# A change to a kernel

A Trainium2 kernel in raw Bass. Each change is traced through the code before it is run; then its result is given, and at the end why.

## The inputs

From the reference program:

~~~python
D_MODEL = 1024
BATCH = 1
SEQ = 512
DEPTH = 1
DEC_BATCH = 8
DEC_SEQ = 8
PAST_LEN = 1024
PAGE_SIZE = 128
HEAD_DIM = 64
N_HEADS = D_MODEL // (2 * HEAD_DIM)
N_KV_HEADS = N_HEADS // 2
KV_GROUP = N_HEADS // N_KV_HEADS
ATTN_WIDTH = N_HEADS * HEAD_DIM
KV_WIDTH = N_KV_HEADS * HEAD_DIM
N_IDX_HEADS = 8
IDX_DIM = 64
TOPK_MAX = 256
Q_BLOCK = 128
ROPE_THETA = 10000.0
POOL_WINDOWS = (2, 4, 8, 16)
N_POOL_GROUPS = len(POOL_WINDOWS)
POOL_WIDTH = D_MODEL // 2
POOL_GROUP = POOL_WIDTH // N_POOL_GROUPS
POOL_HIST = max(POOL_WINDOWS) - 1
N_GROUPS = 4
EXPERTS_PER_GROUP = 8
N_EXPERTS = N_GROUPS * EXPERTS_PER_GROUP
TOP_K = 2
D_EXPERT = D_MODEL // 2
MOE_BLOCK = 128
RMS_EPS = 1e-6
SEGMENTS = (ATTN_WIDTH, KV_WIDTH, KV_WIDTH, N_IDX_HEADS * IDX_DIM, IDX_DIM, N_IDX_HEADS,
            POOL_WIDTH, D_MODEL, D_MODEL)
PROJ_WIDTH = sum(SEGMENTS)
kernel_name = 'dsa_pool_gated_hmoe_step'
~~~

The reference program's inputs, by name, type and shape:

~~~text
x_prompt: float32 [1, 512, 1024]
x_sample: float32 [8, 8, 1024]
cache_k: float32 [1, 80, 128, 4, 64]
cache_v: float32 [1, 80, 128, 4, 64]
cache_idx_k: float32 [1, 80, 128, 64]
state_pool: float32 [1, 8, 15, 512]
page_table: int32 [8, 8]
attn_norm_g: float32 [1, 1024]
w_in: float32 [1, 1024, 4168]
w_pool: float32 [1, 4, 128, 128]
pool_scale: float32 [1, 512]
w_branch_attn: float32 [1, 512, 1024]
w_branch_pool: float32 [1, 512, 1024]
w_out: float32 [1, 1024, 1024]
ffn_norm_g: float32 [1, 1024]
w_router_group: float32 [1, 1024, 4]
b_router_group: float32 [1, 4]
w_router_expert: float32 [1, 1024, 32]
b_router_expert: float32 [1, 32]
w_exp_gate: float32 [1, 32, 1024, 512]
w_exp_up: float32 [1, 32, 1024, 512]
w_exp_down: float32 [1, 32, 512, 1024]
final_norm_g: float32 [1024]
~~~

## The kernel

This version passes the check below. Parts that the changes do not touch are left out, as marked.

~~~python
import numpy as np
from contextlib import ExitStack
import concourse.bass as bass
from concourse import mybir
F32 = mybir.dt.float32
BF16 = mybir.dt.bfloat16
I32 = mybir.dt.int32
ALU = mybir.AluOpType
ACT = mybir.ActivationFunctionType
AX = mybir.AxisListType.X
P = 128
D = 1024
KD = D // P
SEQ, DB, DS = 512, 8, 8
NS = DB * DS
NT = SEQ + NS
PAST, PAGE = 1024, 128
NPAGE = PAST // PAGE
NPHYS = DB * NPAGE * 5 // 4
LS = PAST + DS
HD, NH, NKV, NI = 64, 8, 4, 8
HALF = HD // 2
TILES = 5
PT_TILES = SEQ // P
# ... lines 25 to 39 left out
NEG = 1e30
LOW = -3e38
SCALE = HD ** -0.5
# ... lines 43 to 48 stand in the diff
def split_rows(i, n):
    return rows_of(i) == 64 and n == 512
def constants():
# ... lines 52 to 95 left out
    where, at = {}, 0
    for name, a in parts.items():
        where[name] = (at, a.shape[1])
        at += a.shape[1]
    return where, np.concatenate([np.asarray(a, np.float32) for a in parts.values()], axis=1)
def program(nc, consts, where, x_prompt, x_sample, cache_k, cache_v, cache_idx_k, state_pool, page_table,
# ... lines 102 to 114 left out
    ni_rows = token_rows(ni_prompt, ni_sample, "d")
    GR = P // NPAGE
    RP = PAGE // GR
    k_groups = cache_k[0].rearrange("n (g r) h d -> (n g) (r h d)", g=GR)
    v_groups = cache_v[0].rearrange("n (g r) h d -> (n g) (r h d)", g=GR)
    i_groups = cache_idx_k[0].rearrange("n (g r) d -> (n g) (r d)", g=GR)
    w_in_v = w_in[0].rearrange("(k p) n -> p k n", p=P)
    ctx = ExitStack()
    with ctx:
        AW = 53200
        arena = ctx.enter_context(nc.sbuf_tensor("arena", [P, AW], F32))
        psum = ctx.enter_context(nc.psum_tensor("psum", [P, 8 * 512], F32))
# ... lines 127 to 130 left out
        def at(off, *dims, rows=P):
            n = int(np.prod(dims))
            assert off + n <= AW, (off, dims)
            v = arena[0:rows, off:off + n]
            if len(dims) == 2:
                return v.rearrange("p (a b) -> p a b", b=dims[1])
            if len(dims) == 3:
                return v.rearrange("p (a b c) -> p a b c", b=dims[1], c=dims[2])
            return v
        def const(name, rows=P):
            o, n = where[name]
            return arena[0:rows, o:o + n]
        def bank(b, n=512, rows=slice(0, P), at0=0):
            return psum[rows, b * 512 + at0:b * 512 + at0 + n]
        cst_w = sum(n for _, n in where.values())
# ... lines 146 to 160 stand in the diff
        ss1, rt1, rstd1 = stats[:, 20:25], stats[:, 25:30], stats[:, 30:35]
        ss2, rt2, rstd2 = stats[:, 35:40], stats[:, 40:45], stats[:, 45:50]
        ss3, rt3, rstd3 = stats[:, 50:55], stats[:, 55:60], stats[:, 20:25]
# ... lines 164 to 166 left out
        kiT2 = at(o, NT); o += NT
# ... lines 168 to 170 left out
        wiS = at(o, TILES, NI); o += TILES * NI
        w2T = at(o, NS, rows=NI); o += NS
        expand_b = arena[0:NS, o:o + 256].bitcast(BF16); o += 256
# ... lines 174 to 183 stand in the diff
        msk = arena[0:NS, o:o + LS // 2].bitcast(BF16); o += LS // 2
        QZ = o
        qT = at(o, 4, SEQ)
        idxk = at(o, DB, RP * HD)
# ... lines 188 to 196 left out
        ZB = o
# ... lines 198 to 211 left out
        xin = [at(ZB + i * D, D) for i in range(TILES)]
        qiT = [at(o + s * 512, 4, P) for s in range(2)]; o += 1024
        qS = at(o, DB, 64); o += 512
        kst = at(o, 2, 512); o += 1024
# ... lines 216 to 225 stand in the diff
        kb = at(ZB, 2, RP * 256)
        vb = at(ZB + 4096, 2, RP * 256)
        kTb = [at(ZB + 8192, 2, LS), kTb1]
        vnew = at(KIR, DB, 256, rows=DS)
        BANDS, GAR = where["bandcur"][0], KIR + 2048
        assert where["causal"][0] >= BANDS + 4 * NT and GAR + 4 * NT <= MP
        sgA = [at(BANDS + k * NT, NT) for k in range(4)] + [at(GAR + k * NT, NT) for k in range(4)]
        gb_raw = [at(ZB - 2 * NT + k * NT, NT) for k in range(2)] + [at(MP, NT)] + [at(QZ + k * NT, NT) for k in range(4)]
        assert NT <= 5 * P
        pgi = at(XNT - 80, 8).bitcast(I32)
        gidx = at(XNT - 72, 8).bitcast(I32)
# ... lines 237 to 292 left out
        ident = const("ident")
        tab3 = {n: const(n).rearrange("p (t c) -> p t c", c=HALF) for n in ("cos", "nsin", "sin")}
        band = {n: const(n).rearrange("p (g c) -> p g c", g=NG)
                for n in ("bandcur", "bandprev", "bandfirst", "bandnew", "bandhist")}
# ... lines 297 to 304 stand in the diff
            lg_done ml_done mx_done ex_done pn_done pv_done ot_ev mask_s ebf_ready
            sl_done smx_done sex_done srec_done spv_done son_done sot_done sot_ev knew_ev att_all
            g_done raw_ev gs_done gate_ev br_ev m_done h_done h_add sq2 rt2 rs2 xs2_r x2t x2e xn2_r r_done r_add
# ... lines 308 to 314 left out
        s_idx = sem("idxpage_in")
        s_kin = [sem(f"kpage_in{b}") for b in range(2)]
        s_vin = [sem(f"vpage_in{b}") for b in range(2)]
        s_xst = [sem(f"xn2_stored{s}") for s in range(2)]
        M = [{n: sem(f"{n}{s}") for n in
# ... lines 320 to 343 stand in the diff
        for n, (kind, _) in enumerate(JOBS):
            if kind == "k":
                stored[n % 2] += 16
            STORED_AT.append(stored[n % 2])
        def stores_done(eng):
            eng.wait_ge(S["ki_out"], 16 * TILES)
# ... lines 350 to 355 left out
        def _(sp):
            c0 = where["lane"][0] + 1
# ... lines 358 to 371 stand in the diff
                s, what = n % 2, RING_LOADS[n]
                if isinstance(what, tuple):
                    c = slice(512 * what[1], 512 * what[1] + 512)
                    heads = w_branch_attn[0].rearrange("(r g j d) n -> g d r j n", r=2, g=2, j=2)
                    for g in range(2):
                        for r in range(2):
                            sp.dma_start(ring[s][64 * g:64 * g + 64, 2 * r:2 * r + 2, :], heads[g, :, r, :, c]).then_inc(s_ring[s], 16)
                    sp.dma_start(ring[s][:, 4:8, :], w_branch_pool[0].rearrange("(k p) n -> p k n", p=P)[:, :, c]).then_inc(s_ring[s], 16)
# ... lines 380 to 403 stand in the diff
            with nc.allow_non_contiguous_dma(reason="router weights and rows for all partitions"):
                sp.dma_start(g2row, ffn_norm_g.to_broadcast([P, D])).then_inc(S["late_in"], 16)
                sp.dma_start(fgrow, final_norm_g.unsqueeze(0).to_broadcast([P, D])).then_inc(S["late_in"], 16)
                sp.dma_start(rbias[:, 0:EG], b_router_group.to_broadcast([P, EG])).then_inc(S["late_in"], 16)
                sp.dma_start(rbias[:, EG:], b_router_expert.to_broadcast([P, NE])).then_inc(S["late_in"], 16)
                sp.wait_ge(S["wr_zero"], 1)
                sp.dma_start(wr[:, :, 0:EG], w_router_group[0].rearrange("(k p) n -> p k n", p=P)).then_inc(S["late_in"], 16)
                sp.dma_start(wr[:, :, EG:EG + NE], w_router_expert[0].rearrange("(k p) n -> p k n", p=P)).then_inc(S["late_in"], 16)
# ... lines 412 to 416 left out
            def load_expert(i, s, first=False, gate=True, up=True):
# ... lines 418 to 423 left out
                if up:
                    sp.dma_start(flat(wu[s]), u_v[bass.ds(e, 1), :, :].squeeze(0)).then_inc(m["wu_in"], 16)
                if not first:
# ... lines 427 to 437 stand in the diff
            sp.wait_ge(s_xst[0], 48)
            sp.wait_ge(s_xst[1], 32)
# ... lines 440 to 480 left out
        def _(pe):
            jn, tn = [0], [0]
            def j_bank():
                if jn[0] >= 2:
                    pe.wait_ge(S["je"], jn[0] - 1)
                jn[0] += 1
                return 2 + (jn[0] - 1) % 2
            def t_bank():
                if tn[0] >= 2:
                    pe.wait_ge(S["te"], tn[0] - 1)
                tn[0] += 1
                return (tn[0] - 1) % 2
            def project(i, w, n, late=None):
                r = rows_of(i)
                b = j_bank()
                for k in range(KD):
                    if late and k == KD - 2:
                        late()
                    lhs = xnT[:, k, i * P:i * P + r]
                    if split_rows(i, n):
                        for half in range(2):
                            last = pe.matmul(bank(b, n // 2, slice(64 * half, 64 * half + 64)), lhs, w[:, k, n // 2 * half:n // 2 * half + n // 2],
                                             start=(k == 0), stop=(k == KD - 1))
                    else:
                        last = pe.matmul(bank(b, n, slice(0, r)), lhs, w[:, k, 0:n], start=(k == 0), stop=(k == KD - 1))
# ... lines 506 to 550 stand in the diff
                for k in range(NI // 2):
                    u = j * (NI // 2) + k
                    if k == 0:
                        pe.wait_ge(S["te"], tn[0])
                    if u >= 2:
                        pe.wait_ge(S["rl_ready"], u - 1)
                    for a in range(2):
# ... lines 558 to 571 stand in the diff
            pe.wait_ge(S["const2_in"], 16)
            pe.matmul(bank(6, NS), const("headrep", NI), w2T, start=True, stop=True).then_inc(S["wi_done"], 1)
            pe.wait_ge(S["je"], jn[0])
            pe.wait_ge(S["wl_ready"], 1)
            def turn_pages(bp):
                for b2 in range(2):
# ... lines 578 to 580 left out
                    last.then_inc(S["tp"], 1)
            pe.wait_ge(s_idx, 16 * DB)
            turn_pages(0)
            for bp in range(DB // 2):
# ... lines 585 to 587 left out
                for b2 in range(2):
                    for par in range(2):
                        rows = slice(64 * par, 64 * par + 64)
# ... lines 591 to 659 left out
            for u in range(U + 2):
                if u < U:
# ... lines 662 to 666 left out
                    for a in range(2):
                        rows = slice(64 * a, 64 * a + 64)
# ... lines 669 to 696 left out
            for bp in range(DB // 2):
# ... lines 698 to 735 left out
                for r in range(RP):
                    for b2 in range(2):
                        rows = slice(64 * b2, 64 * b2 + 64)
                        pe.matmul(bank(7, 256, rows), probsT[:, r, rows], vb[:, b2, r * 256:(r + 1) * 256],
                                  start=(r == 0), stop=False)
                for b2 in range(2):
                    rows = slice(64 * b2, 64 * b2 + 64)
# ... lines 743 to 765 left out
            for p3 in range(3):
# ... lines 767 to 769 left out
                for m in range((EARLY - 24) // 2 if p3 == 0 else 0, 4):
                    for hh in range(2):
                        tc = slice(HN * hh, HN * hh + HN)
                        if p3 == 0:
# ... lines 774 to 776 left out
                            last.then_inc(S["g_done"], 1)
                            g_evac("gate_ev")
                        else:
                            for br, src in enumerate((attnT, poT)):
# ... lines 781 to 783 left out
                                last.then_inc(S["g_done"], 1)
                                g_evac("br_ev")
            ring_ready(R_OUT)
            pe.wait_ge(S["m_done"], KD * 2)
            pe.wait_ge(S["late_in"], 96)
            def out_proj(i, half):
                if i >= 2 and half == 0:
                    pe.wait_ge(S["h_add"], i - 1)
# ... lines 792 to 802 stand in the diff
            def turn_2(i):
                r = rows_of(i)
                pe.wait_ge(S["h_add"], i + 1)
                for half in range(2):
# ... lines 807 to 809 left out
                    for k in range(4):
                        kk = 4 * half + k
# ... lines 812 to 839 left out
            for i in range(TILES + 1):
                for j in range(min(i, TILES - 1) + 1):
                    lhs = trib if j == i else oneb
# ... lines 843 to 849 left out
            def turn_x(m, s, n):
                pe.wait_ge(m["xg_in"], 16 * (n + 1))
                pe.sem_inc(S["passed"], 1)
                for k in range(KD):
                    last = pe.transpose(bank(0, CAP, at0=k * CAP), xg[s][:, k:KD * (P - 1) + k + 1:KD], ident[0:CAP, 0:CAP])
                last.then_inc(m["xt_done"], 1)
# ... lines 856 to 920 left out
        def _(act):
            tn = [0]
            def turned(*copies):
                tn[0] += 1
                act.wait_ge(S["tp"], tn[0])
                b = (tn[0] - 1) % 2
# ... lines 927 to 958 stand in the diff
                if job >= 2:
                    act.wait_ge(S["rope_done"], job - 1)
                b = 2 + (jnum - 1) % 2
                i = JOBS[job][1]
                if split_rows(i, 512):
                    act.copy(raw[job % 2][0:r, 0:256], bank(b, 256, slice(0, r)))
                    dst = vnat[0:r, i, :] if JOBS[job][0] == "k" else raw[job % 2][0:r, 256:512]
                    last = act.copy(dst, bank(b, 256, slice(r, 2 * r)))
                else:
                    last = act.copy(raw[job % 2][0:r, 0:n], bank(b, n, slice(0, r)))
# ... lines 969 to 983 stand in the diff
                    act.wait_ge(S["is_done"], u + 1)
                    if u >= 2:
                        act.wait_ge(S["acc_done"], 2 * (u - 1))
# ... lines 987 to 992 stand in the diff
            for bp in range(DB // 2):
                act.wait_ge(S["ss_done"], bp + 1)
                if bp:
                    act.wait_ge(S["sw_done"], bp)
                act.activation(rls, psum[:, 4 * 512:4 * 512 + LS], ACT.Relu).then_inc(S["ss_relu"], 1)
# ... lines 998 to 1000 left out
            act.wait_ge(S["sw_done"], DB // 2)
            natural = sc_s[:, 0:PAST].rearrange("q (p r) -> q r p", r=RP)
            for par in range(2):
                act.copy(natural[:, par::2, :], bank(2 + par, 512, slice(0, NS)).rearrange("q (r p) -> q r p", p=P)).then_inc(S["acc_ev"], 1)
            act.copy(sc_s[:, PAST:LS], bank(7, DS, slice(0, NS))).then_inc(S["acc_ev"], 1)
            def q_turned(i):
                if i < PT_TILES:
                    turned((qT[:, :, i * P:(i + 1) * P], lambda b: bank(b).rearrange("p (k t) -> p k t", t=P)))
                else:
                    copies = []
                    for pr in range(2):
                        for g in range(2):
                            out = qs[64 * g:64 * g + 64, :, pr, 16 * g:16 * g + 16].rearrange("p b (j q) -> p b j q", q=DS)
                            copies.append((out, lambda b, g=g, pr=pr: bank(b, 512, slice(64 * g, 64 * g + 64)).rearrange(
                                "p (h b q) -> p b h q", b=DB, q=DS)[:, :, 4 * pr + 2 * g:4 * pr + 2 * g + 2, :]))
# ... lines 1016 to 1037 stand in the diff
                else:
                    act.copy(unat[0:r, i, :], bank(b, 512, slice(0, r))).then_inc(S["je"], 1)
                if i == 0:
                    k_turned(PT_TILES)
            for i in range(TILES):
                r = rows_of(i)
                act.wait_ge(S["dt_done"], i + 1)
                act.copy(dT[:, :, i * P:i * P + r], bank(4 + i % 2).rearrange("p (g t) -> p g t", t=P)[:, :, 0:r]).then_inc(S["dt_ev"], 1)
            for g in range(NG):
                act.wait_ge(S["po_done"], g + 1)
                act.activation(poT[:, g, 0:SEQ], bank(6 + g % 2), ACT.Copy, scale=pscale[:, g:g + 1])
                act.activation(poT[:, g, SEQ:NT], bank(4 + g % 2, NS), ACT.Copy, scale=pscale[:, g:g + 1]).then_inc(S["po_ev"], 1)
            for n in range(PRE):
                act.wait_ge(S["g_done"], n + 1)
                act.copy(sgA[n // 2][:, HN * (n % 2):HN * (n % 2) + HN], bank(2 + n % 2, HN)).then_inc(S["raw_ev"], 1)
            units = [(i, k) for i in range(PT_TILES) for k in range(NH // 2)]
            U = len(units)
            for u in range(U + 2):
                if u < U:
                    L = P * (units[u][0] + 1)
                    act.wait_ge(S["mx_done"], u + 1)
                    for a in range(2):
                        c = slice(2 * (u % 2) + a, 2 * (u % 2) + a + 1)
                        last = act.activation(prob[u % 2][:, a, 0:L], prob[u % 2][:, a, 0:L], ACT.Exp, bias=nmax[:, c], scale=SCALE,
                                              accum_out=esum[:, c])
# ... lines 1063 to 1155 left out
            for i in range(TILES):
# ... lines 1157 to 1161 left out
                act.activation(psum[0:r, b:b + D], resid[0:r, i, :], ACT.Square, accum_out=ss3[0:r, i:i + 1]).then_inc(S["sq3"], 1)
                act.wait_ge(S["sq3"], i + 1)
                act.activation(rt3[0:r, i:i + 1], ss3[0:r, i:i + 1], ACT.Sqrt, bias=eps[0:r], scale=1.0 / D).then_inc(S["rt3"], 1)
        @block.vector
        def _(dve):
            chain = [0]
            def link(ins):
                chain[0] += 1
                ins.then_inc(S["dvc"], 1)
                dve.wait_ge(S["dvc"], chain[0])
# ... lines 1172 to 1194 stand in the diff
                i = QI_ORDER[j]
                L = P * (i + 1)
                for h in range(NI):
# ... lines 1198 to 1200 left out
                    if h == 0:
                        dve.tensor_scalar(score[i], rl[u % 2][:, a, 0:L], w, None, ALU.mult).then_inc(S["acc_done"], 1)
                    else:
                        dve.wait_ge(S["acc_done"], 2 * u + a)
                        dve.scalar_tensor_tensor(score[i], rl[u % 2][:, a, 0:L], w, score[i], ALU.mult, ALU.add).then_inc(S["acc_done"], 1)
            dve.wait_ge(S["wi_done"], 1)
            dve.tensor_tensor(wl, dmask, bank(6, NS).unsqueeze(1).to_broadcast([P, DB // 2, NS]), ALU.mult).then_inc(S["wl_ready"], 1)
            dve.wait_ge(S["zero_st"], 16)
            mx8, thr, ngt = cols[:, 16:24], cols[:, 23:24], cols[:, 24:25]
            def select(sc, L, k, rows, write_mask):
                w, gt, eq, rk = (a[0:rows, 0:L] for a in (work, gtm, eqm, rnk))
                m8, th, n = mx8[0:rows], thr[0:rows], ngt[0:rows]
                src = sc
                for rnd in range(k // 8):
                    link(dve.max(m8, src))
                    if rnd < k // 8 - 1:
                        link(dve.match_replace(w, m8, src, LOW))
                        src = w
# ... lines 1219 to 1274 left out
            for bp in range(DB // 2):
# ... lines 1276 to 1285 left out
                turned = bank(3, 2 * P).rearrange("p (k b h q) -> p k b h q", k=2, b=2, h=NH)
# ... lines 1287 to 1429 left out
            def final(i):
                r = rows_of(i)
                dve.wait_ge(S["rt3"], i + 1)
                dve.reciprocal(rstd3[0:r, i:i + 1], rt3[0:r, i:i + 1]).then_inc(S["rs3"], 1)
                dve.wait_ge(S["rs3"], i + 1)
                dve.scalar_tensor_tensor(yout[i][0:r, :], resid[0:r, i, :], rstd3[0:r, i:i + 1], fgrow[0:r, :], ALU.mult, ALU.mult).then_inc(S["fin_ready"], 1)
# ... lines 1436 to 1444 left out
        def _(pool):
            chain = [0]
            def link(ins):
                chain[0] += 1
                ins.then_inc(S["plc"], 1)
# ... lines 1450 to 1463 stand in the diff
                b = rtmp[1][0:r, 0:heads * HD].rearrange("p (h a c) -> p h a c", a=2, c=HALF)
                full = [r, heads, HALF]
                def t(name):
                    return tab3[name][0:r, i, :].unsqueeze(1).to_broadcast(full)
                for half in range(2):
# ... lines 1469 to 1517 stand in the diff
            pool.wait_ge(S["u_out"], 32)
            for bp in range(DB // 2):
                if bp:
                    pool.wait_ge(S["tp"], T0 + 32 + 11 * (bp - 1) + 8)
# ... lines 1522 to 1609 left out
OUTS = ((1, SEQ, D), (DB, DS, D), (1, 1, SEQ, NKV, HD), (1, 1, SEQ, NKV, HD), (1, 1, SEQ, HD), (1, 1, HIST, UW),
        (1, DB, DS, NKV, HD), (1, DB, DS, NKV, HD), (1, DB, DS, HD), (1, DB, HIST, UW))
def kernel(**inputs):
# ... lines 1613 to 1615 left out
    where, consts = constants()
# ... lines 1617 to 1620 left out
    outs = [nc.dram_tensor(f"out_{i}", s, F32, kind="ExternalOutput").ap() for i, s in enumerate(OUTS)]
# ... lines 1622 to 1624 left out
~~~

## The check

Each version is built for the chip and then run in the instruction-level simulator with its race detector on. The run must end, and the outputs must be finite and agree with the reference within bounds. A version can fail by a data race, a semaphore race, a deadlock, NaN or inf, wrong values, a read of memory that it has not written, or a refusal by the build. The simulator fills memory that was never written with NaN and refuses most reads of bytes that still belong to an earlier tile. The race detector takes semaphore waits and drains, with what follows from them, as order. Queue order serves between TensorE's matmuls and transposes, except in the row-tile case below; on another engine it does not order a compute instruction's write after an earlier compute instruction's read, whatever the distance. It also counts as data races, when nothing orders them, two engines on one PSUM bank and 32-partition quadrant, reads included; two matmuls from different row tiles of one tiling mode into one bank and quadrant; and two Pool instructions in which different Q7 cores both read or both write the same 16 partitions, the cores being counted from each operand's start partition. A wait on an engine's compute instruction covers its earlier compute instructions. Most reads of SBUF or PSUM bytes last written under another tensor's name are refused, padding included.

## Change 1, to the kernel above

~~~diff
--- before.py
+++ after.py
@@ -43,6 +43,8 @@
 EPS = 1e-6
 C_Q, C_K, C_QI, C_KI, C_U, C_GA, C_GB = 0, 512, 1024, 1536, 1608, 2120, 3144
 KIW = HD + NI
+QIW = NI * HD + KIW
+QIH = QIW // 2
 HN = NT // 2
 def rows_of(i):
     return P if i < PT_TILES else NS
@@ -146,15 +148,17 @@
         XNT = 4160
         ATT = XNT + KD * NT
         POT = ATT + 4 * NT
-        RING = POT + 4 * NT
+        RING = max(POT + 4 * NT, ATT + KD * QIW)
         SLOT = KD * 512
         SMALL = RING + 2 * SLOT
         assert cst_w <= XNT - 80
         xnT = at(XNT, KD, NT)
         attnT = at(ATT, 4, NT)
         poT = at(POT, 4, NT)
+        wqi = at(ATT, KD, QIW)
         ring = [at(RING + s * SLOT, KD, 512) for s in range(2)]
         stats = at(XNT - 64, 64)
+        grow = at(SMALL, P, rows=20)
         gain1 = stats[:, 0:8]
         gain2 = stats[:, 8:16]
         pscale = stats[:, 16:20]
@@ -174,10 +178,9 @@
         cols = at(o, 40); o += 40
         KIR = o
         kir = at(o, TILES, P); o += TILES * P
-        kiraw = at(o, TILES, HD); o += TILES * HD
-        raw = [at(o + s * 512, 512) for s in range(2)]; o += 1024
+        raw = [at(o + s * 576, 576) for s in range(2)]; o += 1152
         roped = [at(o + s * 1024, 1024) for s in range(2)]; o += 2048
-        rtmp = [at(o + s * 512, 512) for s in range(2)]; o += 1024
+        rtmp = [at(o + s * 576, 576) for s in range(2)]; o += 1152
         MP = o
         maskp = {i: at(MP + P * (i * (i + 1) // 2 - 1), P * (i + 1)) for i in range(1, PT_TILES)}
         o += P * 9
@@ -216,10 +219,10 @@
         rls = at(o, LS); o += LS
         wl = at(o, DB // 2, NS); o += DB // 2 * NS
         rl = [at(o + s * 1024, 2, 512) for s in range(2)]; o += 2048
-        xs = [at(o + s * D, D) for s in range(2)]
+        squares = at(o, D)
+        diag = [at(o + D + s * P, P) for s in range(2)]
         unat = at(o, TILES, UW)
         o += 2560
-        kiww = at(o, KD, KIW); o += KD * KIW
         hist = at(o, UW); o += UW
         wpool = at(o, NG, P); o += NG * P
         assert o <= AW
@@ -297,8 +300,8 @@
         dmask = const("dmask").rearrange("p (b c) -> p b c", c=NS)
         expand_f = const("expand", NS)
         S = {n: sem(n) for n in ("""
-            const_in const2_in page_in gain_in kiww_in hist_in wpool_in vnew_in late_in st_ready
-            gi_ready sq_done rt_done rstd_ready xs_ready xt_done xn_ready
+            const_in tab_in const2_in page_in gain_in gain_t wqi_in hist_in wpool_in vnew_in late_in st_ready
+            gi_ready sq_done rt_done dg_ready xt_done xn_ready
             jp je ki_roped rope_done tp te qs_zero wr_zero
             wi_done wl_ready is_done rl_ready acc_done ss_done ss_relu sw_done acc_ev
             ki_out v_out u_out hist_out dt_done dt_ev po_done po_ev
@@ -320,24 +323,25 @@
               ("wg_in wu_in wd_in xg_in xt_done xt_ev gu_done silu h_ready "
                "ht_done ht_ev y_done y_ev y_st").split()} for s in range(2)]
         OV, N0 = M[0], NE // 2
-        RING_LOADS = [w_in_v[:, :, c:c + 512] for c in (C_QI, C_Q, C_K, C_U)]
+        RING_LOADS = [w_in_v[:, :, c:c + 512] for c in (C_Q, C_K, C_U)]
         RING_LOADS += [w_in_v[:, :, c + 512 * mg:c + 512 * mg + 512] for c in (C_GA, C_GB) for mg in range(2)]
         RING_LOADS += [("branch", mg) for mg in range(2)]
         w_out_v = w_out[0].rearrange("(k p) n -> p k n", p=P)
         RING_LOADS += [w_out_v[:, :, 0:512], w_out_v[:, :, 512:1024]]
-        R_QI, R_Q, R_KV, R_U, R_GATES, R_OUT = 0, 1, 2, 3, 4, 10
+        R_Q, R_KV, R_U, R_GATES, R_OUT = 0, 1, 2, 3, 9
         ring_total = [0, 0]
         RING_AT = []
         for n, what in enumerate(RING_LOADS):
             ring_total[n % 2] += 80 if isinstance(what, tuple) else 16
             RING_AT.append(ring_total[n % 2])
-        RING_USED = [(S["jp"], v) for v in (9, 14, 19, 24)] + [(S["g_done"], v) for v in (8, 16, 24, 32, 48, 64)]
+        RING_USED = [(S["jp"], v) for v in (10, 15, 20)] + [(S["g_done"], v) for v in (8, 16, 24, 32, 48, 64)]
         PRE, SAMPLE_G = 6, 22
         EARLY = SAMPLE_G + DB
         assert PRE <= 8 and EARLY <= 32 and EARLY - 16 <= 2 * len(gb_raw)
         QI_ORDER = [1, 2, 3, 4]
+        QI_BANK = {1: 2, 2: 6, 3: 2, 4: 2}
         JOBS = [("qi", i) for i in QI_ORDER] + [("q", i) for i in range(TILES)] + [("k", i) for i in range(TILES)]
-        T_JOB = [3, 4, 5, 6] + list(range(15, 25))
+        T_JOB = [2, 4, 6, 8] + list(range(17, 27))
         T0 = T_JOB[-1]
         stored = {s: 0 for s in range(2)}
         STORED_AT = []
@@ -358,14 +362,9 @@
             sp.dma_start(arena[:, 0:c0], consts[:, 0:c0]).then_inc(S["const_in"], 16)
             for i in range(TILES):
                 sp.dma_start(xin[i][0:rows_of(i), :], x_rows[i]).then_inc(s_x[i], 16)
-            with nc.allow_non_contiguous_dma(reason="a few small columns"):
-                for j in range(NPAGE):
-                    src = page_table[:, j:j + 1].rearrange("b j -> j b").to_broadcast([GR, DB])
-                    sp.dma_start(pgi[GR * j:GR * (j + 1), :], src).then_inc(S["page_in"], 16)
-                sp.dma_start(gain1, attn_norm_g[0].rearrange("(k p) -> p k", p=P)).then_inc(S["gain_in"], 16)
-                sp.dma_start(pscale, pool_scale[0].rearrange("(k p) -> p k", p=P)).then_inc(S["gain_in"], 16)
-                sp.dma_start(gain2, ffn_norm_g[0].rearrange("(k p) -> p k", p=P)).then_inc(S["gain_in"], 16)
-                sp.dma_start(kiww, w_in_v[:, :, C_KI:C_KI + KIW]).then_inc(S["kiww_in"], 16)
+            sp.dma_start(wqi, w_in_v[:, :, C_QI:C_QI + QIW]).then_inc(S["wqi_in"], 16)
+            c1 = where["bandcur"][0]
+            sp.dma_start(arena[:, c0:c1], consts[:, c0:c1]).then_inc(S["tab_in"], 16)
             def load_ring(n):
                 if n >= 2:
                     sp.wait_ge(*RING_USED[n - 2])
@@ -380,24 +379,24 @@
                 else:
                     sp.dma_start(ring[s], what).then_inc(s_ring[s], 16)
             load_ring(0)
-            sp.dma_start(arena[:, c0:cst_w], consts[:, c0:]).then_inc(S["const2_in"], 16)
+            sp.dma_start(arena[:, c1:cst_w], consts[:, c1:]).then_inc(S["const2_in"], 16)
             sp.dma_start(hist[0:DB * HIST, :], state_pool[0].rearrange("b t c -> (b t) c")).then_inc(S["hist_in"], 16)
             sp.dma_start(wpool, w_pool[0].rearrange("g c d -> c g d")).then_inc(S["wpool_in"], 16)
             sp.dma_start(np_sample[0, :, 0:HIST - DS, :], state_pool[0, :, DS:HIST, :]).then_inc(S["hist_out"], 16)
-            for n in range(1, 5):
+            for n in range(1, 4):
                 load_ring(n)
-            sp.wait_ge(S["je"], 19)
+            sp.wait_ge(S["je"], 15)
             sp.wait_ge(S["tp"], T_JOB[-1])
             for s in range(2):
                 sp.wait_ge(s_rs[s], stored[s])
             sp.wait_ge(S["ki_out"], 16 * TILES)
             for b in range(DB):
                 sp.dma_start(vnew[:, b, :], vnat[b * DS:(b + 1) * DS, PT_TILES, :]).then_inc(S["vnew_in"], 16)
-            for n in range(5, 8):
+            for n in range(4, 7):
                 load_ring(n)
             sp.wait_ge(S["att_all"], 1)
             stores_done(sp)
-            load_ring(8)
+            load_ring(7)
             sp.wait_ge(S["gs_done"], len(gb_raw))
             for i in range(TILES):
                 sp.dma_start(resid[0:rows_of(i), i, :], x_rows[i]).then_inc(s_res, 16)
@@ -427,11 +426,11 @@
                     sp.wait_ge(m["y_done"], i)
                 sp.dma_start(flat(wd[s]), d_v[bass.ds(e, 1), :, :].squeeze(0)).then_inc(m["wd_in"], 16)
             load_expert(0, 0, first=True)
-            load_ring(9)
+            load_ring(8)
             sp.wait_ge(M[0]["wg_in"], 16)
             sp.dma_start(flat(wg2), g_v[2]).then_inc(M[0]["wg_in"], 16)
+            load_ring(9)
             load_ring(10)
-            load_ring(11)
             sp.dma_start(flat(wg[1]), g_v[1]).then_inc(M[1]["wg_in"], 16)
             sp.wait_ge(S["h_done"], TILES)
             sp.dma_start(flat(wu[1]), u_v[1]).then_inc(M[1]["wu_in"], 16)
@@ -506,45 +505,53 @@
                 last.then_inc(S["jp"], 1)
             def ring_ready(n):
                 pe.wait_ge(s_ring[n % 2], RING_AT[n])
-            def first_product(i):
-                if i == 0:
-                    pe.wait_ge(S["kiww_in"], 16)
+            def qi_product(i):
+                r = rows_of(i)
                 pe.wait_ge(S["xn_ready"], 2 * (i + 1))
-                project(i, kiww, KIW)
-            pe.wait_ge(S["const_in"], 16)
-            for i in range(TILES):
-                r = rows_of(i)
-                pe.wait_ge(S["xs_ready"], i + 1)
+                b = QI_BANK[i]
+                for k in range(KD):
+                    lhs = xnT[:, k, i * P:i * P + r]
+                    for half in range(2):
+                        out = bank(b, QIH, slice(64 * half, 64 * half + 64)) if r == 64 else bank(b + half, QIH)
+                        last = pe.matmul(out, lhs, wqi[:, k, QIH * half:QIH * half + QIH], start=(k == 0), stop=(k == KD - 1))
+                last.then_inc(S["jp"], 1)
+            def turn_x(i):
+                r = rows_of(i)
+                pe.wait_ge(S["dg_ready"], i + 1)
                 for half in range(2):
                     g = 2 * i + half
                     if g >= 2:
                         pe.wait_ge(S["xn_ready"], g - 1)
                     for k in range(4):
                         kk = 4 * half + k
-                        last = pe.transpose(bank(g % 2, r, at0=k * P), xs[i % 2][0:r, kk * P:(kk + 1) * P], ident[0:r, 0:r])
+                        last = pe.matmul(bank(g % 2, r, at0=k * P), xin[i][0:r, kk * P:(kk + 1) * P], diag[i % 2][0:r, 0:r], start=True, stop=True)
                     last.then_inc(S["xt_done"], 1)
-                if i:
-                    first_product(i - 1)
-            first_product(TILES - 1)
-            ring_ready(R_QI)
-            project(QI_ORDER[0], ring[0], 512)
+            pe.wait_ge(S["const_in"], 16)
+            pe.wait_ge(S["gain_in"], 48)
+            pe.transpose(bank(2, 20), grow, ident[0:20, 0:20]).then_inc(S["gain_t"], 1)
+            for i in range(PT_TILES):
+                turn_x(i)
+            pe.wait_ge(S["wqi_in"], 16)
+            for k in range(KD):
+                last = pe.matmul(bank(6, HD), xnT[:, k, 0:P], wqi[:, k, NI * HD:NI * HD + HD], start=(k == 0), stop=(k == KD - 1))
+            last.then_inc(S["jp"], 1)
+            qi_product(1)
+            turn_x(PT_TILES)
+            pe.wait_ge(S["je"], 1)
+            qi_product(2)
+            jn[0] = 5
             def turn(job, n_blocks, rows, width):
                 pe.wait_ge(S["rope_done"], job + 1)
                 b = t_bank()
                 for k in range(n_blocks):
                     last = pe.transpose(bank(b, rows, at0=k * width), roped[job % 2][0:rows, k * P:(k + 1) * P], ident[0:rows, 0:rows])
                 last.then_inc(S["tp"], 1)
-            def turn_keys():
-                pe.wait_ge(S["ki_roped"], PT_TILES)
+            def turn_keys(*tiles):
+                pe.wait_ge(S["ki_roped"], tiles[-1] + 1)
                 b = t_bank()
-                for i in range(PT_TILES):
-                    last = pe.transpose(bank(b, P, at0=i * P), kir[:, i, :], ident)
+                for n, i in enumerate(tiles):
+                    last = pe.transpose(bank(b, P, at0=n * P), kir[:, i, :], ident)
                 last.then_inc(S["tp"], 1)
-                pe.wait_ge(S["ki_roped"], TILES)
-                b = t_bank()
-                pe.transpose(bank(b, NS), kir[0:NS, PT_TILES, :], ident[0:NS, 0:NS])
-                pe.wait_ge(S["je"], TILES)
-                pe.transpose(bank(b, NS, slice(0, NI), at0=NS), wiS[0:NS, PT_TILES, :], ident[0:NS, 0:NS]).then_inc(S["tp"], 1)
             def index_prompt(j):
                 i = QI_ORDER[j]
                 L = P * (i + 1)
@@ -558,14 +565,27 @@
                         rows = slice(64 * a, 64 * a + 64)
                         last = pe.matmul(bank(4 + 2 * (u % 2) + a, L), qiT[j % 2][rows, k, :], kiT2[rows, 0:L], start=True, stop=True)
                     last.then_inc(S["is_done"], 1)
-            project(QI_ORDER[1], ring[0], 512, late=turn_keys)
-            for j in range(3):
-                if j < 2:
-                    project(QI_ORDER[j + 2], ring[0], 512, late=lambda: turn(j, 4, P, P))
-                else:
-                    ring_ready(R_Q)
-                    project(0, ring[R_Q % 2], 512, late=lambda: turn(j, 4, P, P))
-                index_prompt(j)
+            pe.wait_ge(S["je"], 2)
+            pe.wait_ge(S["xn_ready"], 2 * TILES)
+            qi_product(3)
+            turn_keys(0, 1)
+            turn(0, 4, P, P)
+            index_prompt(0)
+            pe.wait_ge(S["je"], 4)
+            qi_product(PT_TILES)
+            turn_keys(2)
+            turn(1, 4, P, P)
+            index_prompt(1)
+            ring_ready(R_Q)
+            project(0, ring[R_Q % 2], 512)
+            turn_keys(3)
+            turn(2, 4, P, P)
+            index_prompt(2)
+            pe.wait_ge(S["ki_roped"], TILES)
+            b = t_bank()
+            pe.transpose(bank(b, NS), kir[0:NS, PT_TILES, :], ident[0:NS, 0:NS])
+            pe.wait_ge(S["je"], TILES)
+            pe.transpose(bank(b, NS, slice(0, NI), at0=NS), wiS[0:NS, PT_TILES, :], ident[0:NS, 0:NS]).then_inc(S["tp"], 1)
             turn(3, 8, NS, NS)
             pe.wait_ge(S["te"], tn[0])
             pe.wait_ge(S["rl_ready"], 3 * NI // 2)
@@ -792,11 +812,11 @@
                 if i == PT_TILES:
                     for k in range(4 * half, 4 * half + 4):
                         for c in range(2):
-                            last = pe.matmul(bank(4, 512, slice(64 * c, 64 * c + 64)), sgA[k][:, SEQ:NT], ring[c][:, k, :],
+                            last = pe.matmul(bank(4, 512, slice(64 * c, 64 * c + 64)), sgA[k][:, SEQ:NT], ring[(R_OUT + c) % 2][:, k, :],
                                              start=(k == 0), stop=(k == KD - 1))
                 else:
                     for k in range(KD):
-                        last = pe.matmul(bank(4 + 2 * (i % 2) + half), sgA[k][:, i * P:(i + 1) * P], ring[half][:, k, :],
+                        last = pe.matmul(bank(4 + 2 * (i % 2) + half), sgA[k][:, i * P:(i + 1) * P], ring[(R_OUT + half) % 2][:, k, :],
                                          start=(k == 0), stop=(k == KD - 1))
                 if half:
                     last.then_inc(S["h_done"], 1)
@@ -927,32 +947,32 @@
                 for out, src in copies:
                     last = act.copy(out, src(b))
                 last.then_inc(S["te"], 1)
-            def scale_x(i):
-                r = rows_of(i)
-                act.wait_ge(S["rstd_ready"], i + 1)
-                if i >= 2:
-                    act.wait_ge(S["xt_done"], 2 * (i - 1))
-                act.activation(xs[i % 2][0:r, :], xin[i][0:r, :], ACT.Copy, scale=rstd1[0:r, i:i + 1]).then_inc(S["xs_ready"], 1)
+            for row, g in ((0, attn_norm_g), (8, ffn_norm_g), (16, pool_scale)):
+                n = g.shape[1] // P
+                act.dma_start(grow[row:row + n, :], g[0].rearrange("(k p) -> k p", p=P)).then_inc(S["gain_in"], 16)
             act.wait_ge(S["st_ready"], 1)
             act.activation(warm, eps, ACT.Sqrt)
             for i in range(TILES):
                 r = rows_of(i)
                 act.wait_ge(s_x[i], 16)
-                if i >= 2:
-                    act.wait_ge(S["sq_done"], i - 1)
-                act.activation(psum[0:r, (4 + 2 * (i % 2)) * 512:(4 + 2 * (i % 2)) * 512 + D], xin[i][0:r, :], ACT.Square,
-                               accum_out=ss1[0:r, i:i + 1]).then_inc(S["sq_done"], 1)
+                act.activation(squares[0:r, :], xin[i][0:r, :], ACT.Square, accum_out=ss1[0:r, i:i + 1]).then_inc(S["sq_done"], 1)
                 act.wait_ge(S["sq_done"], i + 1)
                 act.activation(rt1[:, i:i + 1], ss1[:, i:i + 1], ACT.Sqrt, bias=eps, scale=1.0 / D).then_inc(S["rt_done"], 1)
-                if i:
-                    scale_x(i - 1)
-            scale_x(TILES - 1)
-            for i in range(TILES):
-                r = rows_of(i)
-                act.wait_ge(S["jp"], i + 1)
-                act.copy(kiraw[0:r, i, :], bank(2 + i % 2, HD, slice(0, r)))
-                act.activation(wiS[0:r, i, :], bank(2 + i % 2, NI, slice(0, r), HD), ACT.Copy,
-                               scale=float(HD ** -0.5 * NI ** -0.5)).then_inc(S["je"], 1)
+            act.wait_ge(S["jp"], 1)
+            act.copy(raw[1][:, 0:HD], bank(6, HD)).then_inc(S["je"], 1)
+            def take_qi(job):
+                i = QI_ORDER[job]
+                r = rows_of(i)
+                act.wait_ge(S["jp"], job + 2)
+                if job == 1:
+                    act.wait_ge(S["ki_roped"], 1)
+                if job >= 2:
+                    act.wait_ge(S["rope_done"], job - 1)
+                b = QI_BANK[i]
+                lo, hi = (bank(b, QIH, slice(0, 64)), bank(b, QIH, slice(64, P))) if r == 64 else (bank(b, QIH), bank(b + 1, QIH))
+                act.copy(raw[job % 2][0:r, 0:QIH], lo)
+                act.copy(raw[job % 2][0:r, QIH:NI * HD + HD], hi[:, 0:QIH - NI])
+                act.activation(wiS[0:r, i, :], hi[:, QIH - NI:QIH], ACT.Copy, scale=float(HD ** -0.5 * NI ** -0.5)).then_inc(S["je"], 1)
             def take_raw(job, jnum, n):
                 r = rows_of(JOBS[job][1])
                 act.wait_ge(S["jp"], jnum)
@@ -969,15 +989,20 @@
                     if JOBS[job][0] == "k":
                         last = act.copy(vnat[0:r, i, :], bank(b, NKV * HD, slice(0, r), n))
                 last.then_inc(S["je"], 1)
-            take_raw(0, 6, 512)
-            turned((kiT2[:, 0:SEQ], lambda b: bank(b)))
-            turned((kiT2[:, SEQ:NT], lambda b: bank(b, NS)), (w2T, lambda b: bank(b, NS, slice(0, NI), NS)))
-            take_raw(1, 7, 512)
+            take_qi(0)
+            take_qi(1)
             for j in range(3):
+                if j < 2:
+                    take_qi(j + 2)
+                else:
+                    take_raw(4, 6, 512)
+                if j == 0:
+                    turned((kiT2[:, 0:2 * P], lambda b: bank(b, 2 * P)))
+                else:
+                    turned((kiT2[:, P * (j + 1):P * (j + 2)], lambda b: bank(b, P)))
                 if j >= 2:
                     act.wait_ge(S["is_done"], (j - 1) * NI // 2)
                 turned((qiT[j % 2], lambda b: bank(b).rearrange("p (k t) -> p k t", t=P)))
-                take_raw(j + 2, 8 + j, 512)
                 L = P * (QI_ORDER[j] + 1)
                 for k in range(NI // 2):
                     u = j * (NI // 2) + k
@@ -987,6 +1012,7 @@
                     at0 = (4 + 2 * (u % 2)) * 512
                     act.activation(rl[u % 2][:, :, 0:L], psum[:, at0:at0 + 1024].rearrange("p (a t) -> p a t", a=2)[:, :, 0:L],
                                    ACT.Relu).then_inc(S["rl_ready"], 1)
+            turned((kiT2[:, SEQ:NT], lambda b: bank(b, NS)), (w2T, lambda b: bank(b, NS, slice(0, NI), NS)))
             turned((qS.rearrange("p b (h q) -> p b h q", q=DS), lambda b: bank(b).rearrange("p (h b q) -> p b h q", b=DB, q=DS)))
             for b2 in range(2):
                 turned((kst[:, b2, :], lambda b: bank(b)))
@@ -1016,22 +1042,22 @@
                     turned(*copies)
             for i in range(TILES):
                 if i:
-                    take_raw(4 + i, 10 + i, 512)
+                    take_raw(4 + i, 6 + i, 512)
                     q_turned(i - 1)
             act.wait_ge(S["qs_zero"], 1)
             def k_turned(i):
                 r = rows_of(i)
                 turned((kT[:, :, i * P:i * P + r], lambda b: bank(b, 2 * P).rearrange("p (k t) -> p k t", t=P)[:, :, 0:r]))
             for i in range(TILES):
-                take_raw(9 + i, 15 + i, 256)
+                take_raw(9 + i, 11 + i, 256)
                 if i:
                     k_turned(i - 1)
                 else:
                     q_turned(PT_TILES)
             for i in range(TILES):
                 r = rows_of(i)
-                act.wait_ge(S["jp"], 20 + i)
-                b = 2 + (19 + i) % 2
+                act.wait_ge(S["jp"], 16 + i)
+                b = 2 + (15 + i) % 2
                 if split_rows(i, 512):
                     act.copy(unat[0:r, i, 0:256], bank(b, 256, slice(0, r)))
                     act.copy(unat[0:r, i, 256:512], bank(b, 256, slice(r, 2 * r))).then_inc(S["je"], 1)
@@ -1172,23 +1198,27 @@
             dve.memset(stats[:, 20:60], 1.0)
             dve.memset(eps, EPS).then_inc(S["st_ready"], 1)
             dve.wait_ge(S["const_in"], 16)
-            def inverse_rms(i):
+            dve.wait_ge(S["gain_t"], 1)
+            link(dve.tensor_copy(stats[:, 0:20], bank(2, 20)))
+            def scaled_ident(i):
                 dve.wait_ge(S["rt_done"], i + 1)
-                dve.reciprocal(rstd1[:, i:i + 1], rt1[:, i:i + 1]).then_inc(S["rstd_ready"], 1)
-            inverse_rms(0)
-            inverse_rms(1)
-            dve.wait_ge(S["gain_in"], 48)
+                link(dve.reciprocal(rstd1[:, i:i + 1], rt1[:, i:i + 1]))
+                if i >= 2:
+                    dve.wait_ge(S["xt_done"], 2 * (i - 1))
+                dve.tensor_scalar(diag[i % 2], ident, rstd1[:, i:i + 1], None, ALU.mult).then_inc(S["dg_ready"], 1)
+            scaled_ident(0)
+            scaled_ident(1)
             for g in range(2 * TILES):
                 i, half = g // 2, g % 2
                 r = rows_of(i)
-                if half == 0 and i + 2 < TILES:
-                    inverse_rms(i + 2)
-                if g == 2:
-                    dve.wait_ge(S["page_in"], 16 * NPAGE)
-                    dve.tensor_scalar(gidx, pgi, float(GR), const("lane"), ALU.mult, ALU.add).then_inc(S["gi_ready"], 1)
                 dve.wait_ge(S["xt_done"], g + 1)
                 dve.tensor_tensor(xnT[:, 4 * half:4 * half + 4, i * P:i * P + r], bank(g % 2).rearrange("p (k t) -> p k t", t=P)[:, :, 0:r],
                                   gain1[:, 4 * half:4 * half + 4].unsqueeze(2).to_broadcast([P, 4, r]), ALU.mult).then_inc(S["xn_ready"], 1)
+                if half and i + 2 < TILES:
+                    scaled_ident(i + 2)
+                if g == 3:
+                    dve.wait_ge(S["page_in"], 16 * NPAGE)
+                    dve.tensor_scalar(gidx, pgi, float(GR), const("lane"), ALU.mult, ALU.add).then_inc(S["gi_ready"], 1)
             dve.wait_ge(S["const2_in"], 16)
             dve.tensor_copy(expand_b, expand_f).then_inc(S["ebf_ready"], 1)
             for j in range(3):
@@ -1450,14 +1480,15 @@
                 pool.wait_ge(S["plc"], chain[0])
             def gather(out, src, index, done):
                 pool.indirect_dma_start(out, None, src, bass.IndirectOffsetOnAxis(ap=index, axis=0)).then_inc(done, 16)
-            pool.wait_ge(S["gi_ready"], 1)
-            for b in range(DB):
-                gather(idxk[:, b, :], i_groups, gidx[:, b:b + 1], s_idx)
+            with nc.allow_non_contiguous_dma(reason="the page table, a column for each page"):
+                for j in range(NPAGE):
+                    src = page_table[:, j:j + 1].rearrange("b j -> j b").to_broadcast([GR, DB])
+                    pool.dma_start(pgi[GR * j:GR * (j + 1), :], src).then_inc(S["page_in"], 16)
             pool.memset(work[:, 0:SLOTS // P], 0.0).then_inc(S["zero_w"], 1)
             pool.wait_ge(S["zero_w"], 1)
             pool.dma_start(tab_d.rearrange("(p n) a -> p (n a)", p=P), work[:, 0:SLOTS // P].bitcast(I32)).then_inc(S["zero_st"], 16)
             pool.memset(qs, 0.0).then_inc(S["qs_zero"], 1)
-            def rotate(src, i, heads, outs):
+            def rotate(src, i, heads):
                 r = rows_of(i)
                 x = src.rearrange("p (h a c) -> p h a c", a=2, c=HALF)
                 a = rtmp[0][0:r, 0:heads * HD].rearrange("p (h a c) -> p h a c", a=2, c=HALF)
@@ -1469,49 +1500,61 @@
                     pool.tensor_tensor(a[:, :, half, :], x[:, :, half, :], t("cos"), ALU.mult)
                 pool.tensor_tensor(b[:, :, 0, :], x[:, :, 1, :], t("nsin"), ALU.mult)
                 link(pool.tensor_tensor(b[:, :, 1, :], x[:, :, 0, :], t("sin"), ALU.mult))
-                if outs is None:
-                    for h4 in range(2):
-                        four = slice(4 * HD * h4, 4 * HD * (h4 + 1))
-                        last = pool.tensor_tensor(roped[job % 2][:, four].rearrange("p (j g c) -> p g j c", j=2, g=2),
-                                                  rtmp[0][:, four].rearrange("p (g j c) -> p g j c", j=2, g=2),
-                                                  rtmp[1][:, four].rearrange("p (g j c) -> p g j c", j=2, g=2), ALU.add)
-                    return last
-                for n, out in enumerate(outs):
-                    last = pool.tensor_tensor(out, rtmp[0][0:r, 0:heads * HD].rearrange("p (h c) -> p h c", c=HD),
-                                              rtmp[1][0:r, 0:heads * HD].rearrange("p (h c) -> p h c", c=HD), ALU.add)
-                return last
-            pool.wait_ge(S["const2_in"], 16)
-            for i in range(TILES):
-                r = rows_of(i)
-                pool.wait_ge(S["je"], i + 1)
-                if i:
-                    pool.wait_ge(S["ki_roped"], i)
-                rotate(kiraw[0:r, i, :], i, 1, [kir[0:r, i, HD * d:HD * d + HD].unsqueeze(1) for d in range(2)]).then_inc(S["ki_roped"], 1)
+            def heads_of(t, r, n):
+                return t[0:r, 0:n * HD].rearrange("p (h c) -> p h c", c=HD)
+            def key_out(i, h):
+                r = rows_of(i)
+                c = slice(h * HD, h * HD + HD)
+                for d in range(2):
+                    last = pool.tensor_tensor(kir[0:r, i, HD * d:HD * d + HD], rtmp[0][0:r, c], rtmp[1][0:r, c], ALU.add)
+                last.then_inc(S["ki_roped"], 1)
+            def store_key(i):
                 pool.wait_ge(S["ki_roped"], i + 1)
-                pool.dma_start(ni_rows[i], kir[0:r, i, 0:HD]).then_inc(S["ki_out"], 16)
+                pool.dma_start(ni_rows[i], kir[0:rows_of(i), i, 0:HD]).then_inc(S["ki_out"], 16)
+            pool.wait_ge(S["tab_in"], 16)
+            pool.wait_ge(S["je"], 1)
+            rotate(raw[1][:, 0:HD], 0, 1)
+            key_out(0, 0)
+            store_key(0)
+            pool.wait_ge(S["gi_ready"], 1)
             for job, (kind, i) in enumerate(JOBS):
                 r = rows_of(i)
-                pool.wait_ge(S["je"], 6 + job)
+                if kind == "qi" and job < 2:
+                    for b in range(4 * job, 4 * job + 4):
+                        gather(idxk[:, b, :], i_groups, gidx[:, b:b + 1], s_idx)
+                pool.wait_ge(S["je"], 2 + job)
                 if job:
                     pool.wait_ge(S["rope_done"], job)
                 if job >= 2:
                     pool.wait_ge(S["tp"], T_JOB[job - 2])
                     if STORED_AT[job - 2]:
                         pool.wait_ge(s_rs[job % 2], STORED_AT[job - 2])
-                heads = NKV if kind == "k" else NH
+                heads = {"qi": NI + 1, "q": NH, "k": NKV}[kind]
+                rotate(raw[job % 2][0:r, 0:heads * HD], i, heads)
+                out = roped[job % 2]
+                if kind == "qi":
+                    key_out(i, NI)
                 if kind != "k" and i == PT_TILES:
-                    twice = roped[job % 2][0:r, :].rearrange("p (h d c) -> p h d c", d=2, c=HD)
-                    outs = [twice[:, :, d, :] for d in range(2)]
+                    twice = out[0:r, :].rearrange("p (h d c) -> p h d c", d=2, c=HD)
+                    for d in range(2):
+                        last = pool.tensor_tensor(twice[:, :, d, :], heads_of(rtmp[0], r, NH), heads_of(rtmp[1], r, NH), ALU.add)
                 elif kind == "q":
-                    outs = None
+                    for h4 in range(2):
+                        four = slice(4 * HD * h4, 4 * HD * (h4 + 1))
+                        last = pool.tensor_tensor(out[:, four].rearrange("p (j g c) -> p g j c", j=2, g=2),
+                                                  rtmp[0][:, four].rearrange("p (g j c) -> p g j c", j=2, g=2),
+                                                  rtmp[1][:, four].rearrange("p (g j c) -> p g j c", j=2, g=2), ALU.add)
                 else:
-                    outs = [roped[job % 2][0:r, 0:heads * HD].rearrange("p (h c) -> p h c", c=HD)]
-                rotate(raw[job % 2][0:r, 0:heads * HD], i, heads, outs).then_inc(S["rope_done"], 1)
+                    n = min(heads, NH)
+                    last = pool.tensor_tensor(heads_of(out, r, n), heads_of(rtmp[0], r, n), heads_of(rtmp[1], r, n), ALU.add)
+                last.then_inc(S["rope_done"], 1)
+                if kind == "qi":
+                    store_key(i)
                 if kind == "k":
                     pool.wait_ge(S["rope_done"], job + 1)
                     pool.dma_start(nk_rows[i], roped[job % 2][0:r, 0:NKV * HD]).then_inc(s_rs[job % 2], 16)
                     pool.dma_start(nv_rows[i], vnat[0:r, i, :]).then_inc(S["v_out"], 16)
-            pool.wait_ge(S["je"], 24)
+            pool.wait_ge(S["je"], 20)
             pool.dma_start(np_prompt[0, 0], unat[P - HIST:P, PT_TILES - 1, :]).then_inc(S["u_out"], 16)
             pool.dma_start(np_sample[0, :, HIST - DS:HIST, :], unat[0:NS, PT_TILES, :]).then_inc(S["u_out"], 16)
             pool.wait_ge(S["po_done"], NG)
~~~

### Trace

**1. Hunks in order.**
- Constants: QIW = 8·64+72 = 584, QIH = 292.
- Layout: RING moves, `wqi` lies over attnT/poT, `grow` at SMALL, kiraw gone, raw/rtmp 576 wide, `squares` and `diag` over unat, kiww gone.
- Semaphores: tab_in, gain_t, wqi_in and dg_ready are new; rstd_ready, xs_ready and kiww_in go.
- Ring tables lose one load; T_JOB and QI_BANK change.
- SP: `wqi` and two constant loads; page loads go to Pool, gain loads to ACT.
- PE: transposes become products with `diag`; query-index products use banks 2/3 and 6/7; keys are turned in parts.
- `out_proj` slots follow R_OUT.
- ACT: squares go to SBUF, `take_qi` is new, jp numbers are renumbered.
- DVE: gain copy and `scaled_ident`.
- Pool: page loads first, zeroing before `gi_ready`, gathers split, keys roped as a ninth head.

**2. Layout.** ATT = 4160+4608 = 8768, and POT+2304 = 13376. ATT+8·584 = 13440 = RING, so the ring start moves 64 words up. Against that, kiraw gives back 320, raw and rtmp take 128 each, and kiww gives back 576. The end of the layout, at `wpool`, comes down by 576. MP−KIR = 640+1152+2048+1152 = 4992, and GAR needs KIR+2048+2304 = 4352, so the assert holds. `squares` and `diag` take 1280 of unat's 2560.

**3. Does unat or attnT/poT overwrite something live?** unat is written after `jp` 16, when all PE reads of `diag` are past. poT is written after `po_done`, a later PE instruction than every wqi product. Both close. The first tensor at SMALL, which `grow` overlays, is `kiT2` (the omitted lines before it set `o`); nothing printed writes there before `gain_t`.

**4. Gains.** Three ACT loads put 8, 8 and 4 rows at 0, 8 and 16, with 48 on gain_in. PE waits 48 and `const_in`, turns [20,128] into bank 2, and DVE copies 20 columns, matching gain1, gain2 and pscale. May PE rewrite bank 2 too early? `qi_product(1)` waits `xn_ready` 4, and those DVE instructions follow the linked copy. Closed.

**5. Product with diag.** out = xin.T @ diag: [128, r], column t scaled by rstd of token t. That equals the old scaled transpose. Each block has start=True; nothing accumulates, so the bank-wide bit clear described by the Trainium skill's PSUM page does no harm. Both operands are fp32 in SBUF and start at partition 0. xin's load is ordered by s_x → ACT → rt_done → dg_ready.
- diag[0] for i=2: DVE waits xt_done 2. For i=3 it waits 4, for i=4 it waits 6.
- PE tile 2 waits dg_ready 3, produced after g=1, which needs xt_done 2, already issued. Tile 4 waits dg_ready 5, produced after g=5. No cycle.
- Rows 64–127 of tile 4 have ss1 = 1.0 from the memset.
- `squares` is rewritten only after `sq_done` i+1.

**6. Numbers.** jp: key 0 is 1; qi tiles 1, 2, 3, 4 are 2 to 5; q is 6–10, k 11–15, u 16–20. `take_qi(job)` waits job+2 and gives je job+2. `take_raw(4+i, 6+i)`, `9+i, 11+i` and `16+i` agree. With `jn[0] = 5` the first project waits je 4 and takes bank 3; ACT computes 2+(6−1)%2 = 3. The next waits je 5, bank 2. U uses 2+(15+i)%2 on both sides.

**7. PSUM conflicts.**
- Key 0 is in bank 6; `qi_product(2)` on 6/7 waits je 1.
- `qi_product(3)` on 2/3 waits je 2, the copy of tile 1.
- Tile 4 in bank 2 waits je 4.
- Bank 3, project(0), was freed by je 4.
- Can `index_prompt(0)` at u=1 write 6/7 before ACT reads tile 2? Its first k waits te 2, and ACT issues those turns after take_qi(1) and take_qi(2). A wait on an ACT compute instruction covers earlier ACT compute instructions. Closed.
- First t_bank use on banks 0/1: PE has waited xn_ready 10, so DVE's reads are over.
- Tile 4's halves go to quadrants 0–1 and 2–3, with separate start clears; both are K=128 products with no row tiles.

**8. Columns.** lo gives 0..291, hi 0..283 gives raw 292..575, and hi 284..291 is wqi 576..583, the head weights. The key is raw 512..575, head index 8. `key_out(i, NI)` reads rtmp 512..575. wiS tile 0 is never written, but QI_ORDER omits tile 0, and PE transposes only tile 4 after je 5.

**9. Turns.** Keys 0,1 give tp 1, job 0 tp 2; then 3, 4; 5, 6; sample keys 7, job 3 8. Eight page turns take 9–16, and q/k jobs 17–26: T_JOB agrees. Job 2 needs tp 2, job 3 tp 4, job 4 tp 6, job 5 tp 8. ACT's turned order matches: keys, queries, three times, then the sample pair, then qS. qiT[0] reuse at j=2 waits is_done 4. kiT2 columns are ready for L = 256, 384 and 512.

**10. Pool hazards.** raw[1] holds key 0; take_qi(1) waits ki_roped 1, after the rotation. rtmp for job 0 is written after store_key(0) waited for ki_roped 1; later jobs wait rope_done. rotate links its last write, so the readers that follow are ordered. Deadlock: gi_ready needs g=3 and page_in 128, which Pool issues at its start with no wait. ACT's take_qi(2) needs rope_done 1, which needs je 2. No cycle.

**11. Pool's earlier memsets.** `work` and `qs` are now zeroed without `gi_ready`. Could `work` lie over xin, being loaded at that time? xin starts at ZB, and the declarations from ZB on are omitted, as is qs. The old order gave protection only for the tiles read by gi_ready. This stays open; the printed lines do not show an overlap.

**12. Ring.** Loads: Q 0, K 1, U 2, gates 3–6, branch 7–8, out 9–10. RING_USED gives jp 10, 15, 20, then g_done 8, 16, 24, 32, 48, 64, matching. SP's vnew load waits je 15 (all k copies), tp 26 and ki_out. Gate parity flips; out_proj is corrected through R_OUT, while the gate products' slot lines are omitted. Slot expressions printed for Q already use `% 2`.

**13. Constants.** Pool reads the tables after tab_in. The order of entries around bandcur is omitted; the assert puts causal after the bands. Whether expand or dmask precedes bandcur, and so depends on tab_in rather than const2_in, cannot be read. PE and later DVE work are past tab_in through Pool's chain; the early `expand_b` copy waits const2_in.

**14. Weighing.** Counts, banks and copies agree throughout. The riskiest access that is fully printed is index_prompt(0) on banks 6/7, closed by the te wait. What remains are the unprinted positions of `work`, `qs` and `expand` and the gate slots; a fault there would most likely be a data race. The forecast is a pass.

Verdict before the run: it passes the check (chance of passing: 66 in 100).

### Result

The version passed the check. It also gave the right result on a Trainium2 chip.

## Why change 1 passed

A near version failed with a data race:

~~~text
RaceCondition: Single-core race (core 0)
READ(arena) without proper synchronization with prior op WRITE(arena) that updates ring_in0 to 160, but this READ only waited on ring_in0 >= 144. The prior op is SDMA packets on HWDGE queue of SP (qSPDynamicHW) engines 0,1,2,3,4,5,6,7,8,9,10,11,12,13,14,15 (#53 on engine 0).
Prior Instruction I-128 :  SP DMACopy wait:S[g_done]>=64 out=[dt.float32@arena_set+13440:[[53200, 128], [512, 8], [1, 512]]] in=[dt.float32@in_w_out_set+512:[[1024, 128], [131072, 8], [1, 512]]] queue=qSPDynamicHW mode=Copy oob_is_err=True cce_op=AluOpType.bypass single_packet=False ant_dge_precooked=True  update:S[ring_in0]+=16
[cut]
~~~

From that version to this one:

~~~diff
--- before.py
+++ after.py
@@ -813,9 +813,9 @@
                     for k in range(4 * half, 4 * half + 4):
                         for c in range(2):
-                            last = pe.matmul(bank(4, 512, slice(64 * c, 64 * c + 64)), sgA[k][:, SEQ:NT], ring[c][:, k, :],
+                            last = pe.matmul(bank(4, 512, slice(64 * c, 64 * c + 64)), sgA[k][:, SEQ:NT], ring[(R_OUT + c) % 2][:, k, :],
                                              start=(k == 0), stop=(k == KD - 1))
                 else:
                     for k in range(KD):
-                        last = pe.matmul(bank(4 + 2 * (i % 2) + half), sgA[k][:, i * P:(i + 1) * P], ring[half][:, k, :],
+                        last = pe.matmul(bank(4 + 2 * (i % 2) + half), sgA[k][:, i * P:(i + 1) * P], ring[(R_OUT + half) % 2][:, k, :],
                                          start=(k == 0), stop=(k == KD - 1))
                 if half:
~~~

The easiest place to break is the ring's parity. With one load dropped, `R_OUT` goes from 10 to 9. Load 9, `w_out_v[:, :, 0:512]`, lands in slot 1, and load 10, the upper 512 columns, in slot 0. `ring_ready(R_OUT)` therefore waits for `s_ring[1]` at 16·3+80+16 = 144. This version reads `ring[(R_OUT + half) % 2]`, which is slot 1 for half 0, and `ring[(R_OUT + c) % 2]` for the sample tile.

The near version kept `ring[half]` and `ring[c]`. The message names the write into arena+13440, which is RING slot 0, from `w_out`+512. That is load 10, bringing ring_in0 to 160 (16·4+80 = 144 after load 8, plus 16). The reader had waited only for 144 on ring_in0. The reader's own line is cut; it is likely the half-0 matmul of `out_proj`. Even without the race, that version would multiply each half by the other half's weights (not run). The old kernel was right with `ring[half]` because 10 is even.

The rule comes from the code and the message: a read of a ring slot must follow the wait for the load that fills it. The Trainium skill's DMA page adds that only the full count means the data landed. The wait for load 10 stands in lines left out.

The trace in hindsight. The forecast was right. Step 12 decided it: "out_proj is corrected through R_OUT", though it did not count the slot totals, 144 in slot 1 and 160 in slot 0. Step 11 has one false statement: "the declarations from ZB on are omitted". `xin`, `qiT`, `qS`, `kst`, `rl`, `squares` and `diag` are printed; the places of `work` and `qs` are not. Steps 3, 9, 11, 12 and 13 rested partly on left-out lines: what lies at SMALL, some page turns, `work` and `qs`, the gate slots, and the order of constants. The passing run shows no race there in the simulator; on the chip, only that the result was right.

To carry over. When a change removes or adds a load in a two-slot ring, check that every reader's slot index follows the load number's parity and that its wait total belongs to that same slot, including readers that used a bare `half` or `c`.
